# A change to a kernel

A Trainium2 kernel in raw Bass. Each change is traced through the code before it is run; then its result is given, and at the end why.

## The inputs

From the reference program:

~~~python
D_MODEL = 1024
BATCH = 1
SEQ = 1024
DEPTH = 1
DEC_BATCH = 8
DEC_SEQ = 16
PAST_LEN = 2048
CHUNK = 64
Q_BLOCK = 128
HEAD_DIM = 64
N_HEADS_A = 8
N_HEADS_B = 8
WIDTH_A = N_HEADS_A * HEAD_DIM
WIDTH_B = N_HEADS_B * HEAD_DIM
MIX_WIDTH = WIDTH_A + WIDTH_B
IN_DIM = 4 * WIDTH_A + N_HEADS_A + 4 * WIDTH_B
EPS = 1e-6
FORGET_BIAS_INIT = 3.0
kernel_name = "fox_stickbreak_hybrid_stream_step"
_drawn_inputs = setup_inputs
def setup_inputs(seed: int = 0) -> dict:
    key = jax.random.key(seed)
    ks = jax.random.split(key, 16)
    nrm = lambda k, shape: jax.random.normal(k, shape, jnp.float32)
    cache_a = (DEPTH, DEC_BATCH, PAST_LEN, N_HEADS_A, HEAD_DIM)
    cache_b = (DEPTH, DEC_BATCH, PAST_LEN, N_HEADS_B, HEAD_DIM)
    return {
        "x_prompt": nrm(ks[0], (BATCH, SEQ, D_MODEL)),
        "x_sample": nrm(ks[1], (DEC_BATCH, DEC_SEQ, D_MODEL)),
        "cache_fox_k": nrm(ks[2], cache_a),
        "cache_fox_v": nrm(ks[3], cache_a),
        "cache_fox_logf": jax.nn.log_sigmoid(FORGET_BIAS_INIT + nrm(ks[4], (DEPTH, DEC_BATCH, PAST_LEN, N_HEADS_A))),
        "cache_sb_k": nrm(ks[5], cache_b),
        "cache_sb_v": nrm(ks[6], cache_b),
        "norm_g": 1.0 + 0.01 * nrm(ks[7], (DEPTH, D_MODEL)),
        "w_in": nrm(ks[8], (DEPTH, D_MODEL, IN_DIM)) * D_MODEL ** -0.5,
        "b_f": FORGET_BIAS_INIT + 0.1 * nrm(ks[9], (DEPTH, N_HEADS_A)),
        "out_norm_a": 1.0 + 0.01 * nrm(ks[10], (DEPTH, WIDTH_A)),
        "out_norm_b": 1.0 + 0.01 * nrm(ks[11], (DEPTH, WIDTH_B)),
        "w_out": nrm(ks[12], (DEPTH, MIX_WIDTH, D_MODEL)) * MIX_WIDTH ** -0.5,
        "final_norm_g": 1.0 + 0.01 * nrm(ks[13], (D_MODEL,)),
    }
def setup_inputs(seed=0):
    import zlib
    import numpy as np
    out = dict(_drawn_inputs(seed))
    spreads = {}
    factors = {'norm_g': 5.707,
     'out_norm_a': 61.212,
     'out_norm_b': 61.87,
     'final_norm_g': 29.968,
     'cache_fox_logf': 5.071}
    for name, (base, spread) in spreads.items():
        noise = np.random.default_rng([zlib.crc32(name.encode()), seed]).standard_normal(out[name].shape)
        drawn = base * np.exp(spread * noise) if base else spread * noise
        out[name] = __import__('jax').numpy.asarray(drawn.astype(out[name].dtype))
    for name, factor in factors.items():
        out[name] = (out[name] * factor).astype(out[name].dtype)
    return out
~~~

## The kernel

This version passes the check below. Parts that the changes do not touch are left out, as marked.

~~~python
from contextlib import ExitStack
import concourse.bass as bass
from concourse import mybir
F32 = mybir.dt.float32
F32R = mybir.dt.float32r
BF16 = mybir.dt.bfloat16
ALU = mybir.AluOpType
ACT = mybir.ActivationFunctionType
AX = mybir.AxisListType
P = 128
EPS = 1e-6
MASKED = -(2.0 ** 100)
LOWEST = -3.0e38
def build(nc, x_prompt, x_sample, cache_fox_k, cache_fox_v, cache_fox_logf, cache_sb_k, cache_sb_v,
          norm_g, w_in, b_f, out_norm_a, out_norm_b, w_out, final_norm_g,
          y_prompt, y_sample, fk_p, fv_p, ff_p, sk_p, sv_p, fk_s, fv_s, ff_s, sk_s, sv_s, stages=4):
    _, SEQ, D = x_prompt.shape
    _, DB, PAST, H, HD = cache_fox_k.shape
    DS = x_sample.shape[1]
    KD = D // P
    TP = SEQ // P
    T = TP + 1
    TOK = T * P
    W = H * HD
    NPAIR = H // 2
    IN = w_in.shape[2]
    SCALE = HD ** -0.5
    KEYS = PAST + DS
    CH = PAST // 512
    assert (DB * DS, W, KD, TP, CH, H) == (P, 512, 8, 8, 4, 8)
    BLOCK_AT = [0, W, 2 * W, 3 * W + H, 4 * W + H, 5 * W + H, 6 * W + H, 7 * W + H]
    F_AT = 3 * W
    NB = len(BLOCK_AT)
    q_d = nc.dram_tensor("q_scratch", (TOK, 2 * W), F32).ap()
    z_d = nc.dram_tensor("z_scratch", (TOK, 2 * W), F32).ap()
    c_d = nc.dram_tensor("c_scratch", (H, SEQ), F32).ap()
# ... lines 37 to 42 left out
    def rows(ap):
        return ap[0].rearrange("b s h d -> (b s) (h d)")
    fkp, fvp, skp, svp = rows(fk_p), rows(fv_p), rows(sk_p), rows(sv_p)
    fks, fvs, sks, svs = rows(fk_s), rows(fv_s), rows(sk_s), rows(sv_s)
    def block_rows(c, rows, sample):
        kind, g = c % 4, c // 4
        if kind in (0, 3):
            return (z_d if kind else q_d)[rows, g * W:g * W + W]
        at = [[[fkp, fks], [skp, sks]], [[fvp, fvs], [svp, svs]]][kind - 1][g][sample]
        return at if sample else at[rows]
    sems = ExitStack()
    def sem(name):
        return sems.enter_context(nc.semaphore(name))
    def allocator(stack, kind):
        make = nc.sbuf_tensor if kind == "sbuf" else nc.psum_tensor
        return lambda name, shape, dt: stack.enter_context(make(name, shape, dt))
    with sems, ExitStack() as keep:
# ... lines 60 to 78 left out
        m_stat = sb("m_stat", [P, 3, T, 4], F32)
# ... lines 80 to 101 left out
        o_nat = sb_o("o_nat", [P, T, D], F32)
# ... lines 103 to 148 left out
        zt = sb4("zt", [P, 2, D], F32)
# ... lines 150 to 156 left out
        junk = sb4("junk", [P, D], F32)
        four.close()
        bank = allocator(keep, "psum")("bank", [P, 8, 512], F32)
        U, TR = 0, 4
        SC, PTB, PV, MI = 0, 4, 6, 7
        DSC, DNEW, MIX = 4, 6, 7
        def flat(ap):
            return ap.rearrange("p a b -> p (a b)")
# ... lines 165 to 180 left out
        lf_stored, c8_stored = sem("lf_stored"), sem("c8_stored")
        def plain_wait(eng, semaphore, value):
            eng.wait_ge(semaphore, value)
            eng.nop(nofuse=True)
        def x_rows(t):
            return xp_v[t] if t < TP else xs_v
        def sp_project(sp):
            def load_x(t):
                if t >= 2:
                    sp.wait_ge(h_ready, t - 1)
                sp.dma_start(x_in[:, t % 2, :], x_rows(t)).then_inc(x_loaded[t % 2], 16)
            def load_w(c, half):
                if c >= 1:
                    sp.wait_ge(wlo_done, 2 * (c - 1) + half + 1)
                sp.dma_start(w_raw[:, half], w_v[:, half * 4:half * 4 + 4, BLOCK_AT[c]:BLOCK_AT[c] + W]
                             ).then_inc(w_loaded[half], 16)
            def store(c, r, s):
                sp.wait_ge(u_moved, 9 * c + 3 * r + s + 1)
                sample = isinstance(r, int) and 3 * r + s == TP
                sp.dma_start(block_rows(c, bass.ds((3 * r + s) * P, P), sample), u_out[:, s, :]).then_inc(u_stored[s], 16)
            load_x(0)
            sp.dma_start(ng_b[:], norm_g.to_broadcast([P, D])
# ... lines 203 to 241 left out
        def act_project(act):
            def w_split(c, half):
                act.wait_ge(w_loaded[half], 16 * (c + 1))
                if not isinstance(c, int) or c >= 2:
                    act.wait_ge(u_ready, 9 * (c - 1))
                act.activation(w_hi[:, split_parity[0], half * 4:half * 4 + 4, :], w_raw[:, half], ACT.Copy
                               ).then_inc(whi_done, 1)
            split_parity = [0]
            def h_square(t):
                act.wait_ge(x_loaded[t % 2], 16 * (t // 2 + 1))
                if t >= 1:
                    act.wait_ge(htp_ready, 2 * t)
                act.activation(h_nat[:], x_in[:, t % 2, :], ACT.Square, accum_out=stat[:, t:t + 1]).then_inc(sq_done, 1)
            def h_hi(t):
                for b in range(2):
                    act.wait_ge(htp_ready, 2 * t + b + 1)
                    act.activation(hT_hi[:, 4 * b:4 * b + 4, t * P:t * P + P],
                                   bank[:, TR + b, :].rearrange("p (k s) -> p k s", k=4), ACT.Copy
                                   ).then_inc(hhi_done, 1)
            def u_move(c, t):
                act.wait_ge(u_ready, 9 * c + t + 1)
                if not isinstance(c, int) or 9 * c + t >= 3:
                    act.wait_ge(u_stored[t % 3], 16 * (3 * c + t // 3))
                act.activation(u_out[:, t % 3, :], bank[:, U + t % 3, :], ACT.Copy).then_inc(u_moved, 1)
            def block(c, par, split):
                for t in range(T):
                    u_move(c, t)
                    if split and t in (1, 4):
                        split_parity[0] = 1 - par
                        w_split(c + 1, 0 if t == 1 else 1)
# ... lines 272 to 307 left out
            def w_lo_part(c, half, par):
                dve.wait_ge(whi_done, 2 * c + half + 1)
                dve.tensor_tensor(w_lo[:, par, half * 4:half * 4 + 4, :], w_raw[:, half],
                                  w_hi[:, par, half * 4:half * 4 + 4, :].bitcast(F32), ALU.subtract
                                  ).then_inc(wlo_done, 1)
            def h_scale(t):
                dve.wait_ge(sq_done, t + 1)
                dve.tensor_scalar(stat[:, 16 + t:17 + t], stat[:, t:t + 1], 1.0 / D, EPS, ALU.mult, ALU.add
                                  ).then_inc(ms_done, 1)
                dve.wait_ge(rstd_done, t + 1)
                dve.scalar_tensor_tensor(out=h_nat[:], in0=x_in[:, t % 2, :], scalar=stat[:, 32 + t:33 + t],
                                         in1=ng_b[:], op0=ALU.mult, op1=ALU.mult).then_inc(h_ready, 1)
            def h_lo(t):
                for b in range(2):
                    dve.wait_ge(hhi_done, 2 * t + b + 1)
                    dve.tensor_tensor(hT_lo[:, 4 * b:4 * b + 4, t * P:t * P + P],
                                      bank[:, TR + b, :].rearrange("p (k s) -> p k s", k=4),
                                      hT_hi[:, 4 * b:4 * b + 4, t * P:t * P + P].bitcast(F32), ALU.subtract
                                      ).then_inc(hlo_done, 1)
# ... lines 327 to 358 left out
        def pool_project(pool):
            for t in range(T):
                pool.wait_ge(ms_done, t + 1)
                pool.tensor_tensor(stat[:, 32 + t:33 + t], stat[:, 16 + t:17 + t], neghalf[:, 0:1], ALU.pow
                                   ).then_inc(rstd_done, 1)
        def pe_project(pe):
            def h_transpose(t):
                pe.wait_ge(h_ready, t + 1)
                if t >= 1:
                    pe.wait_ge(hlo_done, 2 * t)
                for b in range(2):
                    for k in range(4):
                        mm = pe.transpose(bank[:, TR + b, k * P:k * P + P], h_nat[:, (4 * b + k) * P:(4 * b + k + 1) * P],
                                          ident[:])
                    mm.then_inc(htp_ready, 1)
            def multiply(c, t, par):
                if not isinstance(c, int) or 9 * c + t >= 3:
                    pe.wait_ge(u_moved, 9 * c + t - 2)
                for k in range(KD):
                    for n, (a, b) in enumerate(((hT_hi, w_hi), (hT_hi, w_lo), (hT_lo, w_hi))):
                        mm = pe.matmul(bank[:, U + t % 3, :], a[:, k, t * P:t * P + P], b[:, par, k, :],
                                       start=(k == 0 and n == 0), stop=(k == KD - 1 and n == 2))
                mm.then_inc(u_ready, 1)
            def block(c, par):
                pe.wait_ge(wlo_done, 2 * (c + 1))
                for t in range(T):
                    multiply(c, t, par)
# ... lines 386 to 413 left out
        PREP = [("k", 0, 0), ("k", 0, 1), ("q", 0, 1), ("q", 0, 0), ("k", 1, 0), ("k", 1, 1), ("q", 1, 1), ("q", 1, 0)]
        NU = TP
        TRB = [(TP - u + 1) // 2 for u in range(NU)]
        TRA = [sum(TRB[:u]) for u in range(NU + 1)]
        NTR = TRA[NU]
# ... lines 419 to 431 left out
        def pt_bank(p, u, n, sbg):
            lr = TRA[u] + n
            if sbg:
                return pt_moved_dve, NTR * 2 + NTR * (p - 4) + lr + 1
            return (pt_moved_dve if lr % 2 else pt_moved_act), NTR // 2 * p + lr // 2 + 1
        def sc_view(hh, n):
            return flat(bank[:, SC + 2 * hh:SC + 2 * hh + 2, :])[:, 0:n]
        def sp_prompt(sp):
# ... lines 440 to 444 left out
            def load_twice(dst, src, col, s):
                for hh in range(2):
                    rows_of = src[0:SEQ, bass.ds(col + hh * HD, HD)].rearrange("(t p) d -> p t d", p=P)
                    for half in range(2):
                        sp.dma_start(dst[:, :, hh, half * HD:half * HD + HD], rows_of).then_inc(s, 16)
            def load_qk(p, sbg):
                load_twice(k_nat, skp if sbg else fkp, (p - 4 if sbg else p) * P, k_loaded)
                load_twice(q_nat, q_d, p * P, q_loaded)
            def load_v(p, sbg):
                src = (svp if sbg else fvp)[:, bass.ds((p - 4 if sbg else p) * P, P)]
                sp.dma_start(v_nat[:], src.rearrange("(t p) e -> p t e", p=P)).then_inc(v_loaded, 16)
            load_qk(0, False)
            load_v(0, False)
            def load_c(p):
                row = c_d[bass.ds(2 * p, 2)].rearrange("h s -> (h s)").rearrange("(o n) -> o n", o=1)
                sp.dma_start(flat(c_b), row.to_broadcast([P, 2 * SEQ])).then_inc(cb_loaded, 16)
            load_c(0)
            with nc.allow_non_contiguous_dma(reason="1024 values in all"):
# ... lines 463 to 465 left out
            def next_pair(p, sbg):
                sp.wait_ge(prep_tp, 8 * (p + 1))
                load_qk(p + 1, sbg)
                sp.wait_ge(pv_done, NU * (p + 1))
                load_v(p + 1, sbg)
# ... lines 471 to 484 left out
        def pe_prompt(pe):
# ... lines 486 to 575 left out
            def turn_outputs(p, half):
                pe.wait_ge(ot_moved, 2 * p + half + 1)
                if first_pair(p) and half == 0:
                    pe.wait_ge(sn_moved, 4)
                else:
                    pe.wait_ge(on_done, 2 * p + half)
                for t in range(4):
                    mm = pe.transpose(bank[:, MI, t * P:t * P + P], oT[:, t * P:t * P + P], ident[:])
                mm.then_inc(otr_ready, 1)
# ... lines 585 to 603 left out
            pair(7, True, last=True)
        def wait_unit_free(eng, p, u):
            if u < 2:
                if not first_pair(p):
                    eng.wait_ge(pt_ready, NTR * p)
            else:
                eng.wait_ge(pt_ready, NTR * p + TRA[u - 1])
        def move_pt(eng, p, u, n, sbg):
            i = TP - 1 - u
            lr = TRA[u] + n
            w = 512 if 2 * n + 1 <= i else 256
            eng.wait_ge(pt_ready, NTR * p + lr + 1)
            if n == 0 or not sbg:
                if u > 0 or not first_pair(p):
                    eng.wait_ge(pv_done, NU * p + u)
            return pT[:, n, 0:w], bank[:, PTB + lr % 2, 0:w]
        def act_prompt(act):
            def prep(p):
                for m, (kind, hh, seg) in enumerate(PREP):
                    act.wait_ge(prep_tp, 8 * p + m + 1)
                    if m == 0 and not first_pair(p):
                        act.wait_ge(sc_ready, 16 * p)
                    dst = k_hl if kind == "k" else q_hh
                    act.activation(dst[:, hh, 512 * seg:512 * seg + 512], bank[:, SC + m % 4, :], ACT.Copy
                                   ).then_inc(prep_hi, 1)
            def softmax(p, u):
                n = (TP - u) * P
                if u == 0 and not first_pair(p):
                    act.wait_ge(rinv_done, 2 * p)
                for hh in range(2):
                    act.wait_ge(negmax_ready, 16 * p + 2 * u + hh + 1)
                    x = pr[:, u % 2, hh, 0:n]
                    act.activation(x, x, ACT.Exp, bias=negmax[:, u % 2, hh:hh + 1], scale=SCALE,
                                   accum_out=rowsum[:, TP - 1 - u, hh:hh + 1]).then_inc(pf_ready, 1)
            def sigmoids(p, u):
                n = (TP - u) * P
                wait_unit_free(act, p, u)
                for hh in range(2):
                    act.wait_ge(sc_ready, 16 * p + 2 * u + hh + 1)
                    act.activation(om[:, u % 2, hh, 0:n], sc_view(hh, n), ACT.Sigmoid, scale=-SCALE).then_inc(sig_step, 1)
                    act.activation(pr[:, u % 2, hh, 0:n], sc_view(hh, n), ACT.Sigmoid, scale=SCALE).then_inc(s_moved, 1)
            def move_o(p, half):
                act.wait_ge(pv_done, NU * p + 4 * half + 4)
                if not (first_pair(p) and half == 0):
                    act.wait_ge(otr_ready, 2 * p + half)
                act.activation(oT[:], bank[:, PV, :], ACT.Copy).then_inc(ot_moved, 1)
# ... lines 650 to 669 left out
        def dve_prompt(dve):
# ... lines 671 to 683 left out
            def prep(p):
                for m, (kind, hh, seg) in enumerate(PREP):
                    dve.wait_ge(prep_hi, 8 * p + m + 1)
                    cols = slice(512 * seg, 512 * seg + 512)
                    if kind == "q":
                        dve.tensor_tensor(q_ll[:, hh, cols], bank[:, SC + m % 4, :], q_hh[:, hh, cols].bitcast(F32),
                                          ALU.subtract).then_inc(prep_done, 1)
                    else:
                        dve.tensor_tensor(k_hl[HD:P, hh, cols], bank[HD:P, SC + m % 4, :],
                                          k_hl[HD:P, hh, cols].bitcast(F32), ALU.subtract).then_inc(prep_done, 1)
# ... lines 694 to 707 left out
            def scans(p, u):
                n = (TP - u) * P
                for hh in range(2):
                    dve.wait_ge(s_moved, 16 * p + 2 * u + hh + 1)
                    x = om[:, u % 2, hh, 0:n][:, ::-1]
                    dve.tensor_tensor_scan(x, x, x, 1.0, ALU.mult, ALU.bypass).then_inc(scan_done, 1)
# ... lines 714 to 729 left out
            def pair(p, sbg, last=False):
                for u in range(NU + 1):
                    if u < NU:
                        scans(p, u) if sbg else maxima(p, u)
                    if u >= 1:
                        for n in range(TRB[u - 1]):
                            if sbg or (TRA[u - 1] + n) % 2 == 1:
                                dve.tensor_copy(*move_pt(dve, p, u - 1, n, sbg)).then_inc(pt_moved_dve, 1)
                    if u == 5:
# ... lines 739 to 758 left out
            def pair(p):
                for u in range(NU):
                    n = (TP - u) * P
                    for hh in range(2):
                        pool.wait_ge(scan_done, 16 * (p - 4) + 2 * u + hh + 1)
                        x = pr[:, u % 2, hh, 0:n - 1]
                        pool.tensor_tensor(x, x, om[:, u % 2, hh, 1:n], ALU.mult).then_inc(pb_ready, 1)
# ... lines 766 to 778 left out
        K_IN = [cache_fox_k, cache_sb_k]
        V_IN = [cache_fox_v, cache_sb_v]
        NC1 = CH + 1
        def cache_chunk(cache, b, c):
            return cache[0, bass.ds(b, 1), c * 512:c * 512 + 512].rearrange("o (t p) h d -> p (o t) (h d)", p=P)
        def load_k(sp, n, g, b, c):
            if not (isinstance(n, int) and n == 0):
                sp.wait_ge(kt_ready, 16 * (n - 1) + 4 * c + 4)
            sp.dma_start(k_ring[:, c], cache_chunk(K_IN[g], b, c)).then_inc(kd_loaded[c], 16)
        def sp_decode(sp):
            def load_v(n, g):
                b = n - 8 * g
                for c in range(CH):
                    if isinstance(n, int) and n == 0:
                        if c == 0:
                            sp.wait_ge(chl_ready, 2)
                    else:
                        sp.wait_ge(vd_used, 4 * n - 3 + c)
                    sp.dma_start(v_ring[:, c], cache_chunk(V_IN[g], b, c)).then_inc(vd_loaded[c], 16)
                if not (isinstance(n, int) and n == 0):
                    sp.wait_ge(dpv_done, n)
                sp.dma_start(v_new[:], (svs if g else fvs)[bass.ds(b * DS, DS)]).then_inc(vn_loaded, 16)
            def step(n, gk, gv):
                if gk is not None:
                    for c in range(CH):
                        load_k(sp, n + 1, gk, n + 1 - 8 * gk, c)
                load_v(n, gv)
            step(0, 0, 0)
            with sp.Fori(1, 7) as n:
                step(n, 0, 0)
            step(7, 1, 0)
            with sp.Fori(8, 15) as n:
                step(n, 1, 1)
            step(15, None, 1)
        def decode_steps(eng, logits, outputs):
            logits(0, 0)
            logits(1, 0)
            outputs(0, 0)
            with eng.Fori(2, 8) as n:
                logits(n, 0)
                outputs(n - 1, 0)
            logits(8, 1)
            outputs(7, 0)
            with eng.Fori(9, 16) as n:
                logits(n, 1)
                outputs(n - 1, 1)
            outputs(15, 1)
        def pe_decode(pe):
            def turn_keys(n, c):
                pe.wait_ge(kd_loaded[c], 16 * (n + 1))
                for j in range(NPAIR):
                    if c or not (isinstance(n, int) and n == 0):
                        pe.wait_ge(kt_moved_dve if j % 2 else kt_moved_act, 8 * n + 2 * (c - 1) + j // 2 + 1)
                    for t in range(4):
                        mm = pe.transpose(bank[:, j, t * P:t * P + P], k_ring[:, c, t, j * P:j * P + P], ident[:])
                    mm.then_inc(kt_ready, 1)
            def dot(n, c, g):
                out = bank[:, DSC + c % 2, :] if c < CH else bank[:, DNEW, 0:DS]
                cols = slice(c * 512, c * 512 + 512) if c < CH else slice(PAST, KEYS)
                if c == 0:
                    pe.wait_ge(cur_ready, 3 * n + 3 if g == 0 else 8 + 2 * n + 2)
                    if isinstance(n, int) and n == 0:
                        pe.wait_ge(chl_ready, 2)
                if c < CH:
                    if c >= 2:
                        pe.wait_ge(dsc_moved, NC1 * n + c - 1)
                    elif not (isinstance(n, int) and n == 0):
                        pe.wait_ge(dsc_moved, NC1 * n - 2 + c - 1)
                    pe.wait_ge(kt_moved_act, 8 * n + 2 * c + 2)
# ... lines 848 to 857 left out
            def logits(n, g):
                turn_keys(n, 0)
                turn_keys(n, 1)
                dot(n, 0, g)
                turn_keys(n, 2)
                dot(n, 1, g)
                turn_keys(n, 3)
                for c in range(2, NC1):
                    dot(n, c, g)
            def outputs(m, g):
                pe.wait_ge(dps_ready if g else dpf_ready, m + 1 - 8 * g)
                last = isinstance(m, int) and m == 15
                pe.wait_ge(kt_moved_act, 8 * m + (8 if last else 16))
                pe.wait_ge(kt_moved_dve, 8 * m + (8 if last else 16))
# ... lines 872 to 877 left out
                pe.transpose(bank[0:DS, DNEW, P:2 * P], d_p[:, PAST:KEYS], ident[:]).then_inc(dpt_ready, 1)
                if isinstance(m, int) and m == 0:
                    pe.wait_ge(on_done, 2 * 2 * NPAIR)
                else:
# ... lines 882 to 899 left out
            decode_steps(pe, logits, outputs)
        def key_move(eng, n, c, j):
            eng.wait_ge(kt_ready, 16 * n + 4 * c + j + 1)
            if c >= 2:
                eng.wait_ge(dsc_ready, NC1 * n + c - 1)
            elif not (isinstance(n, int) and n == 0):
                eng.wait_ge(dsc_ready, NC1 * n - 2 + c)
            return kT[:, c % 2, j, :], bank[:, j, :]
        def logit_bank(c):
            return bank[:, DSC + c % 2, :] if c < CH else bank[:, DNEW, 0:DS]
        def logit_cols(c):
            return slice(c * 512, c * 512 + 512) if c < CH else slice(PAST, KEYS)
        def is_first(n):
            return isinstance(n, int) and n == 0
        def act_decode(act):
            act.wait_ge(otr_ready, 4 * NPAIR)
            def keys(n, c):
                for j in (0, 2):
                    act.activation(*key_move(act, n, c, j), ACT.Copy).then_inc(kt_moved_act, 1)
            def sigmoids(n, c):
                act.wait_ge(dsc_ready, NC1 * n + c + 1)
                if c == 0:
                    if isinstance(n, int):
                        act.wait_ge(dpf_ready, 8)
                    else:
                        act.wait_ge(dps_ready, n - 8)
                act.activation(d_om[:, logit_cols(c)], logit_bank(c), ACT.Sigmoid, scale=-SCALE).then_inc(dsig_step, 1)
                act.activation(d_s[:, logit_cols(c)], logit_bank(c), ACT.Sigmoid, scale=SCALE).then_inc(dsc_moved, 1)
            def logits(n, g):
# ... lines 929 to 939 left out
                else:
                    act.wait_ge(dneg_ready, n + 1)
                    if not is_first(n):
                        act.wait_ge(dinv_done, n)
                        act.wait_ge(dpt_ready, NC1 * n)
                    act.activation(d_p[:], d_s[:], ACT.Exp, bias=d_neg[:, 0:1], scale=SCALE, accum_out=d_sum[:]
                                   ).then_inc(dpf_ready, 1)
            decode_steps(act, logits, lambda m, g: None)
        def dve_decode(dve):
# ... lines 949 to 953 left out
            def keys(n, c):
                for j in (1, 3):
                    dve.tensor_copy(*key_move(dve, n, c, j)).then_inc(kt_moved_dve, 1)
            def maxima(n, c):
                if c == 0 and not is_first(n):
                    dve.wait_ge(dpf_ready, n)
                plain_wait(dve, dsc_ready, NC1 * n + c + 1)
                w = 512 if c < CH else DS
                dve.tensor_tensor_reduce(d_s[:, logit_cols(c)], logit_bank(c), zero[:, 0:1].to_broadcast([P, w]),
                                         1.0, LOWEST, ALU.add, ALU.max, d_max[:, c:c + 1]).then_inc(dsc_moved, 1)
# ... lines 964 to 979 left out
            def outputs(m, g):
                if g == 0:
                    dve.wait_ge(dpf_ready, m + 1)
                    if not is_first(m):
                        dve.wait_ge(od_moved, m)
                    dve.reciprocal(d_inv[:], d_sum[:]).then_inc(dinv_done, 1)
                for c in range(NC1):
                    dve.wait_ge(dpt_ready, NC1 * m + c + 1)
                    if c == 0 and not is_first(m):
                        dve.wait_ge(dpv_done, m)
                    if c < CH:
# ... lines 991 to 993 left out
                n = m + 1
                if not isinstance(n, int) or n < 16:
                    if g == 1 or (isinstance(m, int) and m == 7):
                        scan(n)
                dve.wait_ge(dpv_done, m + 1)
                if not is_first(m):
                    dve.wait_ge(dotr_ready, m)
                if g == 0:
# ... lines 1002 to 1006 left out
                for hh in range(2):
                    part = slice(hh * HD, hh * HD + HD)
                    src = bank[part, MIX, P:2 * P].rearrange("p (j h s) -> p j h s", j=NPAIR, h=2)[:, :, hh, :]
                    mv = dve.tensor_copy(oT_s[part, g, :, bass.ds((m - 8 * g) * DS, DS)], src)
                mv.then_inc(dot_moved, 1)
            def scan(n):
                dve.wait_ge(dsc_moved, NC1 * n + NC1)
                x = d_om[:, ::-1]
                dve.tensor_tensor_scan(x, x, x, 1.0, ALU.mult, ALU.bypass).then_inc(dscan_done, 1)
            decode_steps(dve, logits, outputs)
        def pool_decode(pool):
            pool.wait_ge(otr_ready, 4 * NPAIR)
            pool.wait_ge(sn_moved, 4)
            def current(n, g):
                b = n - 8 * g
                if not is_first(n):
                    pool.wait_ge(dsc_ready, NC1 * n)
                pool.tensor_copy(q_cur[:], qs[:, g, bass.ds(b, 1)].rearrange("p o j m -> p (o j) m")).then_inc(cur_ready, 1)
                pool.tensor_copy(kn_cur[:], kns[:, g, :, bass.ds(b * DS, DS)]).then_inc(cur_ready, 1)
                if g == 0:
                    pool.tensor_copy(pick_cur[:], pickf[:, bass.ds(b, 1)].rearrange("p o m -> p (o m)")).then_inc(cur_ready, 1)
            def product(n):
                pool.wait_ge(dscan_done, n - 7)
                pool.wait_ge(dpt_ready, NC1 * n)
                pool.tensor_tensor(d_p[:, 0:KEYS - 1], d_s[:, 0:KEYS - 1], d_om[:, 1:KEYS], ALU.mult).then_inc(dps_ready, 1)
# ... lines 1032 to 1042 left out
        wr_loaded = [sem(f"wr_loaded{c}") for c in range(4)]
        wohi_done, wolo_done = sem("wohi_done"), sem("wolo_done")
        z_loaded, xm_loaded = [sem("z_loaded0"), sem("z_loaded1")], [sem("xm_loaded0"), sem("xm_loaded1")]
        so_ready, so_moved = sem("so_ready"), sem("so_moved")
        msq_done, mms_done, mroot_done = sem("msq_done"), sem("mms_done"), sem("mroot_done")
        sg_done, zg_done, zs_done = sem("sg_done"), sem("zg_done"), sem("zs_done")
        y_ready, ytp_ready, yhi_done, ylo_done = sem("y_ready"), sem("ytp_ready"), sem("yhi_done"), sem("ylo_done")
        m_ready, xo_done, xsq_done, xms_done, xroot_done = (
            sem("m_ready"), sem("xo_done"), sem("xsq_done"), sem("xms_done"), sem("xroot_done"))
        yo_done, y_stored = sem("yo_done"), sem("y_stored")
        w_in_ring = k_ring[:, :, :, :].rearrange("p a b c -> p (a b c)").rearrange("p (k e) -> p k e", k=KD)
        OB = 2
        def sp_merge(sp):
            for c in range(4):
                sp.wait_ge(kt_ready, 16 * 16)
                sp.dma_start(w_in_ring[:, 2 * c:2 * c + 2, :], wo_v[:, 2 * c:2 * c + 2, :]).then_inc(wr_loaded[c], 16)
            sp.wait_ge(dot_moved, 16)
            sp.wait_ge(so_moved, 2)
            sp.dma_start(gn_b[:, 0:W], out_norm_a.to_broadcast([P, W])).then_inc(b_loaded, 16)
            sp.dma_start(gn_b[:, W:D], out_norm_b.to_broadcast([P, W])).then_inc(b_loaded, 16)
            sp.dma_start(fg_b[:], final_norm_g.rearrange("(o d) -> o d", o=1).to_broadcast([P, D])).then_inc(b_loaded, 16)
            def load(t, par):
                if not isinstance(t, int) or t >= 2:
                    sp.wait_ge(y_ready, 2 * (t - 1))
                    sp.wait_ge(xo_done, t - 1)
                sp.dma_start(zt[:, par], z_d[bass.ds(t * P, P)]).then_inc(z_loaded[par], 16)
                src = xs_v if isinstance(t, int) and t == TP else x_prompt[0, bass.ds(t * P, P)]
                sp.dma_start(xt[:, par], src).then_inc(xm_loaded[par], 16)
            def store(t):
                sp.wait_ge(yo_done, t + 1)
                dst = ys_v if isinstance(t, int) and t == TP else y_prompt[0, bass.ds(t * P, P)]
                sp.dma_start(dst, o_nat[:, bass.ds(t, 1)].rearrange("p o d -> p (o d)")).then_inc(y_stored, 16)
            load(0, 0)
            load(1, 1)
            with sp.Fori(1, TP // 2) as t2:
                for par in range(2):
                    load(2 * t2 + par, par)
                    store(2 * t2 + par - 2)
            load(TP, 0)
            for t in range(TP - 2, T):
                store(t)
            sp.wait_ge(y_stored, 16 * T)
        def act_merge(act):
            for c in range(4):
                act.wait_ge(wr_loaded[c], 16)
                if c == 0:
                    act.wait_ge(dps_ready, 8)
                act.activation(wo_hi[:, 2 * c:2 * c + 2, :], w_in_ring[:, 2 * c:2 * c + 2, :], ACT.Copy).then_inc(wohi_done, 1)
            act.wait_ge(so_moved, 2)
            def front(t, par):
                for g in range(2):
                    if not is_first(t) or g:
                        act.wait_ge(msq_done, 2 * t + g)
                    if g == 0 and not is_first(t) and not (isinstance(t, int) and t == 1):
                        act.wait_ge(xsq_done, t - 1)
                    act.activation(junk[:, g * W:g * W + W], o_nat[:, bass.ds(t, 1), g * W:g * W + W].rearrange("p o d -> p (o d)"),
                                   ACT.Square, accum_out=m_stat[:, 0, bass.ds(t, 1), g:g + 1].rearrange("p o d -> p (o d)")
                                   ).then_inc(msq_done, 1)
                act.wait_ge(z_loaded[par], 16 * ((t - par) // 2 + 1) if isinstance(t, int) else half_count(t, par))
                if not is_first(t):
                    act.wait_ge(zs_done, t)
                act.activation(sg[:], zt[:, par], ACT.Sigmoid).then_inc(sg_done, 1)
                for b in range(2):
                    act.wait_ge(ytp_ready, 2 * t + b + 1)
                    if b == 0 and not (isinstance(t, int) and t < 2):
                        act.wait_ge(m_ready, 2 * (t - 1))
                    act.activation(yT_hi[:, par, 4 * b:4 * b + 4, :], bank[:, b, :].rearrange("p (k s) -> p k s", k=4),
                                   ACT.Copy).then_inc(yhi_done, 1)
            def back(t, par):
                act.wait_ge(xo_done, t + 1)
                act.wait_ge(msq_done, 2 * (t + 2) if not (isinstance(t, int) and t == TP) else 2 * T)
                if not is_first(t):
                    act.wait_ge(xsq_done, t)
                act.activation(junk[:], o_nat[:, bass.ds(t, 1)].rearrange("p o d -> p (o d)"), ACT.Square,
                               accum_out=m_stat[:, 0, bass.ds(t, 1), 2:3].rearrange("p o d -> p (o d)")).then_inc(xsq_done, 1)
            merge_order(act, front, back)
        def merge_order(eng, front, back):
            front(0, 0)
            front(1, 1)
            back(0, 0)
            front(2, 0)
            back(1, 1)
            with eng.Fori(1, TP // 2) as t2:
                half[0] = t2
                front(2 * t2 + 1, 1)
                back(2 * t2, 0)
                front(2 * t2 + 2, 0)
                back(2 * t2 + 1, 1)
            back(TP, 0)
        half = [None]
        def half_count(t, par):
            return 16 * (half[0] + (1 if par else 2))
        def loads_of(t, par):
            return 16 * ((t - par) // 2 + 1) if isinstance(t, int) else half_count(t, par)
        def row(ap, t):
            return ap[:, bass.ds(t, 1)].rearrange("p o d -> p (o d)")
        def dve_merge(dve):
            for c in range(4):
                dve.wait_ge(wohi_done, c + 1)
                dve.tensor_tensor(wo_lo[:, 2 * c:2 * c + 2, :], w_in_ring[:, 2 * c:2 * c + 2, :],
                                  wo_hi[:, 2 * c:2 * c + 2, :].bitcast(F32), ALU.subtract).then_inc(wolo_done, 1)
            for g in range(2):
                dve.wait_ge(so_ready, g + 1)
                dve.tensor_copy(o_nat[:, TP, g * W:g * W + W], bank[:, g, :]).then_inc(so_moved, 1)
            def front(t, par):
                dve.wait_ge(msq_done, 2 * t + 2)
                dve.tensor_scalar(row(m_stat[:, 1, :, 0:2], t), row(m_stat[:, 0, :, 0:2], t), 1.0 / W, EPS, ALU.mult, ALU.add
                                  ).then_inc(mms_done, 1)
                dve.wait_ge(mroot_done, t + 1)
                dve.wait_ge(zs_done, t + 1)
                if not is_first(t):
                    dve.wait_ge(ytp_ready, 2 * t)
                for g in range(2):
                    dve.scalar_tensor_tensor(out=yg[:, g * W:g * W + W], in0=row(o_nat[:, :, g * W:g * W + W], t),
                                             scalar=row(m_stat[:, 2, :, g:g + 1], t), in1=zt[:, par, g * W:g * W + W],
                                             op0=ALU.mult, op1=ALU.mult).then_inc(y_ready, 1)
                for b in range(2):
                    dve.wait_ge(yhi_done, 2 * t + b + 1)
                    dve.tensor_tensor(yT_lo[:, par, 4 * b:4 * b + 4, :], bank[:, b, :].rearrange("p (k s) -> p k s", k=4),
                                      yT_hi[:, par, 4 * b:4 * b + 4, :].bitcast(F32), ALU.subtract).then_inc(ylo_done, 1)
            def back(t, par):
                dve.wait_ge(m_ready, 2 * t + 2)
                dve.wait_ge(xm_loaded[par], loads_of(t, par) if isinstance(t, int) else 16 * (half[0] + 1))
                dve.tensor_tensor(row(o_nat, t), flat(bank[:, OB + 2 * par:OB + 2 * par + 2, :]), xt[:, par], ALU.add
                                  ).then_inc(xo_done, 1)
                dve.wait_ge(xsq_done, t + 1)
                dve.tensor_scalar(row(m_stat[:, 1, :, 2:3], t), row(m_stat[:, 0, :, 2:3], t), 1.0 / D, EPS, ALU.mult, ALU.add
                                  ).then_inc(xms_done, 1)
                dve.wait_ge(xroot_done, t + 1)
                dve.scalar_tensor_tensor(out=row(o_nat, t), in0=row(o_nat, t), scalar=row(m_stat[:, 2, :, 2:3], t),
                                         in1=fg_b[:], op0=ALU.mult, op1=ALU.mult).then_inc(yo_done, 1)
            dve.wait_ge(b_loaded, 48)
            merge_order(dve, front, back)
        def pool_merge(pool):
            pool.wait_ge(b_loaded, 48)
            def front(t, par):
                pool.wait_ge(mms_done, t + 1)
                pool.tensor_tensor(row(m_stat[:, 2, :, 0:2], t), row(m_stat[:, 1, :, 0:2], t), neghalf[:, 0:2], ALU.pow
                                   ).then_inc(mroot_done, 1)
                pool.wait_ge(sg_done, t + 1)
                pool.tensor_tensor(zt[:, par], zt[:, par], gn_b[:], ALU.mult).then_inc(zg_done, 1)
                pool.wait_ge(zg_done, t + 1)
                pool.tensor_tensor(zt[:, par], zt[:, par], sg[:], ALU.mult).then_inc(zs_done, 1)
            def back(t, par):
                pool.wait_ge(xms_done, t + 1)
                pool.tensor_tensor(row(m_stat[:, 2, :, 2:3], t), row(m_stat[:, 1, :, 2:3], t), neghalf[:, 0:1], ALU.pow
                                   ).then_inc(xroot_done, 1)
            merge_order(pool, front, back)
        def pe_merge(pe):
            pe.wait_ge(dot_moved, 16)
            for g in range(2):
                for j in range(NPAIR):
                    mm = pe.transpose(bank[:, g, j * P:j * P + P], oT_s[:, g, j, :], ident[:])
                mm.then_inc(so_ready, 1)
            def front(t, par):
                pe.wait_ge(y_ready, 2 * t + 2)
                if is_first(t):
                    pe.wait_ge(so_moved, 2)
                else:
                    pe.wait_ge(ylo_done, 2 * t)
                for b in range(2):
                    for k in range(4):
                        mm = pe.transpose(bank[:, b, k * P:k * P + P], yg[:, (4 * b + k) * P:(4 * b + k) * P + P], ident[:])
                    mm.then_inc(ytp_ready, 1)
            def back(t, par):
                pe.wait_ge(ylo_done, 2 * t + 2)
                if not (isinstance(t, int) and t < 2):
                    pe.wait_ge(xo_done, t - 1)
                if is_first(t):
                    pe.wait_ge(wolo_done, 4)
                for half_ in range(2):
                    cols = slice(half_ * W, half_ * W + W)
                    for k in range(KD):
                        for n, (a, b) in enumerate(((yT_hi, wo_hi), (yT_hi, wo_lo), (yT_lo, wo_hi))):
                            mm = pe.matmul(bank[:, OB + 2 * par + half_, :], a[:, par, k, :], b[:, k, cols],
                                           start=(k == 0 and n == 0), stop=(k == KD - 1 and n == 2))
                    mm.then_inc(m_ready, 1)
            merge_order(pe, front, back)
        block_ = keep.enter_context(nc.Block())
        @block_.gpsimd
        def _(pool):
            pool.memset(ident[:], 0.0).then_inc(pool_step, 1)
            pool.memset(neghalf[:], -0.5).then_inc(pool_step, 1)
            pool.wait_ge(pool_step, 2)
            pool.affine_select(out=ident[:], in_=ident[:], compare_op=ALU.not_equal, fill=1.0, base=0,
                               pattern=[[-1, P]], channel_multiplier=1).then_inc(consts, 1)
            pool.memset(identb[:], 0.0).then_inc(pool_step, 1)
            pool.memset(mask[0][:], 0.0).then_inc(pool_step, 1)
            pool.memset(mask[1][:], 0.0).then_inc(pool_step, 1)
            pool.memset(tselb[:], 0.0).then_inc(pool_step, 1)
            pool.memset(zero[:], 0.0).then_inc(pool_step, 1)
            pool.memset(pickf[:], 0.0).then_inc(pool_step, 1)
            pool.wait_ge(pool_step, 8)
            pool.affine_select(out=identb[:], in_=identb[:], compare_op=ALU.not_equal, fill=1.0, base=0,
                               pattern=[[-1, P]], channel_multiplier=1).then_inc(consts, 1)
            for g in range(2):
                pool.affine_select(out=mask[g][:], in_=mask[g][:], compare_op=ALU.is_ge, fill=MASKED, base=-g,
                                   pattern=[[-1, P]], channel_multiplier=1).then_inc(consts, 1)
            pool.affine_select(out=tselb[:].rearrange("p (h t) -> p h t", h=H), in_=tselb[:].rearrange("p (h t) -> p h t", h=H),
                               compare_op=ALU.not_equal, fill=1.0, base=0, pattern=[[0, H], [-1, DS]],
                               channel_multiplier=1).then_inc(consts, 1)
            pick = pickf[:].rearrange("p b (h t) -> p b h t", h=H)
            for half in range(2):
                pool.affine_select(out=pick, in_=pick, compare_op=ALU.not_equal, fill=1.0, base=-DB * H * half,
                                   pattern=[[-H, DB], [-1, H], [0, DS]], channel_multiplier=1).then_inc(consts, 1)
                pool.wait_ge(consts, 6 + half)
            pool_project(pool)
            if stages >= 2:
                pool.memset(qs[:], 0.0).then_inc(qs_zero, 1)
                pool_prompt(pool)
            if stages >= 3:
                pool_decode(pool)
            if stages >= 4:
                pool_merge(pool)
        @block_.sync
        def _(sp):
            sp_project(sp)
            if stages >= 2:
                sp_prompt(sp)
            if stages >= 3:
                sp_decode(sp)
            if stages >= 4:
                sp_merge(sp)
        @block_.scalar
        def _(act):
            act_project(act)
            if stages >= 2:
                act_prompt(act)
            if stages >= 3:
                act_decode(act)
            if stages >= 4:
                act_merge(act)
        @block_.vector
        def _(dve):
            dve_project(dve)
            if stages >= 2:
                dve_prompt(dve)
            if stages >= 3:
                dve_decode(dve)
            if stages >= 4:
                dve_merge(dve)
        @block_.tensor
        def _(pe):
            pe_project(pe)
            if stages >= 2:
                pe.wait_ge(consts, 7)
                pe_prompt(pe)
            if stages >= 3:
                pe_decode(pe)
            if stages >= 4:
                pe_merge(pe)
_INS = ["x_prompt", "x_sample", "cache_fox_k", "cache_fox_v", "cache_fox_logf", "cache_sb_k", "cache_sb_v",
        "norm_g", "w_in", "b_f", "out_norm_a", "out_norm_b", "w_out", "final_norm_g"]
def kernel(**inputs):
# ... lines 1297 to 1301 left out
    for name in _INS:
        a = np.ascontiguousarray(inputs[name])
        arrays[f"in_{name}"] = a
        args.append(nc.dram_tensor(f"in_{name}", a.shape, mybir.dt.from_np(a.dtype), kind="ExternalInput").ap())
# ... lines 1306 to 1309 left out
    for i, shape in enumerate(shapes):
        args.append(nc.dram_tensor(f"out_{i}", shape, F32, kind="ExternalOutput").ap())
    build(nc, *args)
    r = run_bass_kernel_spmd(nc, [arrays], core_ids=[0])
    return tuple(r.results[0][f"out_{i}"] for i in range(len(shapes)))
~~~

## The check

Each version is built for the chip and then run in the instruction-level simulator with its race detector on. The run must end, and the outputs must be finite and agree with the reference within bounds. A version can fail by a data race, a semaphore race, a deadlock, NaN or inf, wrong values, a read of memory that it has not written, or a refusal by the build. The simulator fills memory that was never written with NaN and refuses most reads of bytes that still belong to an earlier tile. The race detector takes semaphore waits and drains, with what follows from them, as order. Queue order serves between TensorE's matmuls and transposes, except in the row-tile case below; on another engine it does not order a compute instruction's write after an earlier compute instruction's read, whatever the distance. It also counts as data races, when nothing orders them, two engines on one PSUM bank and 32-partition quadrant, reads included; two matmuls from different row tiles of one tiling mode into one bank and quadrant; and two Pool instructions in which different Q7 cores both read or both write the same 16 partitions, the cores being counted from each operand's start partition. A wait on an engine's compute instruction covers its earlier compute instructions. Most reads of SBUF or PSUM bytes last written under another tensor's name are refused, padding included.

## Change 1, to the kernel above

~~~diff
--- before.py
+++ after.py
@@ -1061,24 +1061,30 @@
             sp.dma_start(gn_b[:, 0:W], out_norm_a.to_broadcast([P, W])).then_inc(b_loaded, 16)
             sp.dma_start(gn_b[:, W:D], out_norm_b.to_broadcast([P, W])).then_inc(b_loaded, 16)
             sp.dma_start(fg_b[:], final_norm_g.rearrange("(o d) -> o d", o=1).to_broadcast([P, D])).then_inc(b_loaded, 16)
-            def load(t, par):
+            def load_z(t, par):
                 if not isinstance(t, int) or t >= 2:
                     sp.wait_ge(y_ready, 2 * (t - 1))
+                sp.dma_start(zt[:, par], z_d[bass.ds(t * P, P)]).then_inc(z_loaded[par], 16)
+            def load_x(t, par):
+                if not isinstance(t, int) or t >= 2:
                     sp.wait_ge(xo_done, t - 1)
-                sp.dma_start(zt[:, par], z_d[bass.ds(t * P, P)]).then_inc(z_loaded[par], 16)
                 src = xs_v if isinstance(t, int) and t == TP else x_prompt[0, bass.ds(t * P, P)]
                 sp.dma_start(xt[:, par], src).then_inc(xm_loaded[par], 16)
             def store(t):
                 sp.wait_ge(yo_done, t + 1)
                 dst = ys_v if isinstance(t, int) and t == TP else y_prompt[0, bass.ds(t * P, P)]
                 sp.dma_start(dst, o_nat[:, bass.ds(t, 1)].rearrange("p o d -> p (o d)")).then_inc(y_stored, 16)
-            load(0, 0)
-            load(1, 1)
+            load_z(0, 0)
+            load_z(1, 1)
+            load_x(0, 0)
+            load_x(1, 1)
+            load_z(2, 0)
             with sp.Fori(1, TP // 2) as t2:
                 for par in range(2):
-                    load(2 * t2 + par, par)
+                    load_z(2 * t2 + par + 1, 1 - par)
+                    load_x(2 * t2 + par, par)
                     store(2 * t2 + par - 2)
-            load(TP, 0)
+            load_x(TP, 0)
             for t in range(TP - 2, T):
                 store(t)
             sp.wait_ge(y_stored, 16 * T)
@@ -1090,15 +1096,14 @@
                 act.activation(wo_hi[:, 2 * c:2 * c + 2, :], w_in_ring[:, 2 * c:2 * c + 2, :], ACT.Copy).then_inc(wohi_done, 1)
             act.wait_ge(so_moved, 2)
             def front(t, par):
+                if not is_first(t):
+                    act.wait_ge(msq_done, 2 * t)
+                if not (isinstance(t, int) and t < 3):
+                    act.wait_ge(xsq_done, t - 2)
                 for g in range(2):
-                    if not is_first(t) or g:
-                        act.wait_ge(msq_done, 2 * t + g)
-                    if g == 0 and not is_first(t) and not (isinstance(t, int) and t == 1):
-                        act.wait_ge(xsq_done, t - 1)
-                    act.activation(junk[:, g * W:g * W + W], o_nat[:, bass.ds(t, 1), g * W:g * W + W].rearrange("p o d -> p (o d)"),
-                                   ACT.Square, accum_out=m_stat[:, 0, bass.ds(t, 1), g:g + 1].rearrange("p o d -> p (o d)")
-                                   ).then_inc(msq_done, 1)
-                act.wait_ge(z_loaded[par], 16 * ((t - par) // 2 + 1) if isinstance(t, int) else half_count(t, par))
+                    act.activation(junk[:, g * W:g * W + W], row(o_nat[:, :, g * W:g * W + W], t), ACT.Square,
+                                   accum_out=row(m_stat[:, 0, :, g:g + 1], t)).then_inc(msq_done, 1)
+                act.wait_ge(z_loaded[par], front_loads(t, par))
                 if not is_first(t):
                     act.wait_ge(zs_done, t)
                 act.activation(sg[:], zt[:, par], ACT.Sigmoid).then_inc(sg_done, 1)
@@ -1110,30 +1115,29 @@
                                    ACT.Copy).then_inc(yhi_done, 1)
             def back(t, par):
                 act.wait_ge(xo_done, t + 1)
-                act.wait_ge(msq_done, 2 * (t + 2) if not (isinstance(t, int) and t == TP) else 2 * T)
-                if not is_first(t):
-                    act.wait_ge(xsq_done, t)
-                act.activation(junk[:], o_nat[:, bass.ds(t, 1)].rearrange("p o d -> p (o d)"), ACT.Square,
-                               accum_out=m_stat[:, 0, bass.ds(t, 1), 2:3].rearrange("p o d -> p (o d)")).then_inc(xsq_done, 1)
+                act.wait_ge(msq_done, min(2 * (t + 3), 2 * T) if isinstance(t, int) else 2 * (t + 3))
+                act.activation(junk[:], row(o_nat, t), ACT.Square, accum_out=row(m_stat[:, 0, :, 2:3], t)
+                               ).then_inc(xsq_done, 1)
             merge_order(act, front, back)
-        def merge_order(eng, front, back):
-            front(0, 0)
-            front(1, 1)
-            back(0, 0)
-            front(2, 0)
-            back(1, 1)
+        def merge_order(eng, front, back, lag=1):
+            def step(t, par):
+                if not isinstance(t, int) or t < T:
+                    front(t, par)
+                if not isinstance(t, int) or t > lag:
+                    back(t - 1 - lag, (par + 1 + lag) % 2)
+            for t in range(3):
+                step(t, t % 2)
             with eng.Fori(1, TP // 2) as t2:
                 half[0] = t2
-                front(2 * t2 + 1, 1)
-                back(2 * t2, 0)
-                front(2 * t2 + 2, 0)
-                back(2 * t2 + 1, 1)
-            back(TP, 0)
+                step(2 * t2 + 1, 1)
+                step(2 * t2 + 2, 0)
+            for t in range(T, T + 1 + lag):
+                step(t, t % 2)
         half = [None]
-        def half_count(t, par):
-            return 16 * (half[0] + (1 if par else 2))
-        def loads_of(t, par):
-            return 16 * ((t - par) // 2 + 1) if isinstance(t, int) else half_count(t, par)
+        def front_loads(t, par):
+            return 16 * (t // 2 + 1) if isinstance(t, int) else 16 * (half[0] + (1 if par else 2))
+        def back_loads(t, par):
+            return 16 * (t // 2 + 1) if isinstance(t, int) else 16 * (half[0] + (0 if par else 1))
         def row(ap, t):
             return ap[:, bass.ds(t, 1)].rearrange("p o d -> p (o d)")
         def dve_merge(dve):
@@ -1162,7 +1166,7 @@
                                       yT_hi[:, par, 4 * b:4 * b + 4, :].bitcast(F32), ALU.subtract).then_inc(ylo_done, 1)
             def back(t, par):
                 dve.wait_ge(m_ready, 2 * t + 2)
-                dve.wait_ge(xm_loaded[par], loads_of(t, par) if isinstance(t, int) else 16 * (half[0] + 1))
+                dve.wait_ge(xm_loaded[par], back_loads(t, par))
                 dve.tensor_tensor(row(o_nat, t), flat(bank[:, OB + 2 * par:OB + 2 * par + 2, :]), xt[:, par], ALU.add
                                   ).then_inc(xo_done, 1)
                 dve.wait_ge(xsq_done, t + 1)
@@ -1217,7 +1221,7 @@
                             mm = pe.matmul(bank[:, OB + 2 * par + half_, :], a[:, par, k, :], b[:, k, cols],
                                            start=(k == 0 and n == 0), stop=(k == KD - 1 and n == 2))
                     mm.then_inc(m_ready, 1)
-            merge_order(pe, front, back)
+            merge_order(pe, front, back, lag=0)
         block_ = keep.enter_context(nc.Block())
         @block_.gpsimd
         def _(pool):
~~~

### Trace

1. Hunks in order.
 - `sp_merge`: `load` splits into `load_z` (`zt`, `z_loaded`, waits `y_ready`) and `load_x` (`xt`, `xm_loaded`, waits `xo_done`). z runs one tile ahead of x.
 - `act_merge.front`: waits on `msq_done` and `xsq_done` move ahead of the g loop, and the wait between the two squares goes. It touches `junk`, `m_stat` and `o_nat`; the z count comes from `front_loads`.
 - `act_merge.back`: `msq_done` rises to 2(t+3), and the wait `xsq_done, t` goes.
 - `merge_order`: gains `lag` and `step`.
 - `front_loads` and `back_loads` replace `half_count` and `loads_of`.
 - DVE `back` uses `back_loads`. PE passes `lag=0`.

2. Order produced by `step`.
 - With lag 1: t=0 gives F0; t=1 gives F1 (1 > 1 is false); t=2 gives F2, B0 with par (0+2)%2=0.
 - Fori(1,4) gives t2=1: F3, B1 (par 1), F4, B2 (par 0); t2=2: F5, B3, F6, B4; t2=3: F7, B5, F8, B6.
 - The tail t=9,10 gives B7 (par 1) and B8 (par 0), with no fronts since `t < T` is false.
 - With lag 0: F0, F1, B0, F2, B1, then F3, B2, F4, B3 up to F8, B7, and the tail t=9 gives B8 with par (1+1)%2=0.
 - Each front and back occurs once, with parity t%2. PE keeps its old order; ACT, DVE and Pool run backs one step later.

3. Load counts.
 - `front_loads`: F3 at t2=1 wants 16·2=32 on par 1 (z1, z3). F4 wants 16·3=48 on par 0 (z0, z2, z4). F8 at t2=3 wants 16·5=80, the fifth even load. F0 to F2 want 16, 16, 32.
 - `back_loads`: B1 at t2=1 is 16·(1+0)=16; B2 is 32; B5 at t2=3 is 48; B6 is 64; B7 as an integer is 64; B8 is 80.
 - All agree with the loads issued. `half[0]` is set inside each engine's own Fori before `step` uses it.

4. Can two DMAs in flight share one semaphore, which the Trainium skill warns lets partial counts satisfy a wait? z2 waits `y_ready` 2, after DVE F0, which waited `zs_done` 1, then `sg_done` 1, then `z_loaded[0]` 16. x2 waits `xo_done` 1, issued after DVE waited `xm_loaded[0]` 16. Each ring slot has one load outstanding, so no such overlap exists.

5. Does dropping `xo_done` from the z load leave `zt` exposed?
 - `load_z(t)` overwrites the slot of t-2 after `y_ready` 2(t-1), which is both halves of front t-2.
 - The other users of that slot are the ACT sigmoid, waited for through `sg_done`, and the two Pool products, waited for through `zs_done`; DVE waits on the latter before reading.
 - Every reader and writer of the old tile precedes the load. `load_x(t)` keeps `xo_done` t-1, covering the read in B(t-2).
 - The z index reaches 2·3+1+1=8, rows 1024 to 1151 of 1152. The x index in the loop ends at 7, and x8 uses `xs_v`.

6. SP deadlock.
 - Queue: z0, z1, x0, x1, z2; z3 (y 4), x2 (xo 1), store0 (yo 1), z4 (y 6), x3 (xo 2), store1, z5 (y 8), and so on; z7 (y 12), x6 (xo 5), store4, z8 (y 14), x7 (xo 6), store5; x8 (xo 7), stores 6 to 8.
 - B0 now follows F2, which needs z2, issued before store0. F3 needs z3, also before store0.
 - In the steady state z(t) sits behind store(t-4) and so needs B(t-4). F(t) comes after B(t-3), so that is already past. z8 needs B4, and F8 comes after B5.
 - x(t) needs B(t-2), earlier than B(t). The queue advances.

7. Cross-engine deadlock.
 - PE B0 needs `ylo_done` 2 from DVE F0. PE F2 needs `y_ready` 6 and `ylo_done` 4. ACT F2 needs `ytp_ready` 5 and `m_ready` 2; PE issues B0 before F2.
 - DVE B0 needs `m_ready` 2, `xsq_done` 1 (ACT B0 after ACT F2, waiting `msq_done` 6, exactly the six squares issued) and `xroot_done` 1 (Pool B0 after Pool F2).
 - Middle trip: ACT F5 wants `m_ready` 8, that is PE B3, which precedes PE F5. PE B4 wants `xo_done` 3, DVE B2; PE reaches it after F5, and DVE F5 follows B2.
 - Last: PE B7 wants `xo_done` 6 (DVE B5, before F8); PE B8 wants 7 (B6), which needs `m_ready` 14 from PE B6, issued earlier. No cycle appears.

8. `junk` on ACT, which needs semaphore order.
 - F(t) writes both halves. The preceding writers are F(t-1), covered by `msq_done` 2t, and B(t-3), covered by `xsq_done` t-2. F3 waits 1 and F8 waits 6; F0 to F2 have no earlier back.
 - Between g=0 and g=1 the wait is gone, but columns 0:512 and 512:1024 are disjoint, as are `m_stat` columns 0 and 1.
 - B(t) waits 2(t+3): B1 waits 8 and B6 waits 18, each exactly the squares already issued. B7 and B8 cap at 18.

9. B7 follows B6 with no front between, and B8 follows B7. Are these two full `junk` writes unordered now that `xsq_done, t` is gone? ACT B7 waits `xo_done` 8. DVE's add with that increment comes after DVE B6's `dve.wait_ge(xsq_done, t + 1)`, which is 7. So ACT B6's increment precedes the DVE add, which precedes ACT B7. B8 has the same chain through `xsq_done` 8 and `xo_done` 9. The order follows from waits, which the detector accepts.

10. Buffers that relied on DVE doing B(t-2) before F(t).
 - `yT_lo[par]` in F2 overwrites what PE B0 reads. DVE waits `yhi_done` 5; the ACT copy behind it waited `m_ready` 2(t-1)=2. Closed, and in general for F(t) through the same line.
 - `yT_hi` uses that wait directly. `yg` waits `ytp_ready` 2t. `sg` waits `zs_done` t.
 - `o_nat` row t: the B(t) add waits `m_ready` 2t+2, behind `y_ready` 2t+2, so the front reads are complete, and ACT's squares precede DVE F(t). The in-place scale waits `xsq_done` t+1.

11. PSUM: PE F(t) writes banks 0 and 1 after `ylo_done` 2t, which follows ACT's reads too. PE B(t) writes banks 2+2par and 3+2par after `xo_done` t-1, the DVE read of B(t-2). No bank has two engines at once.

12. Build: `row(o_nat[:, :, g * W:g * W + W], t)` and the `m_stat` form already occur in DVE and Pool. The helpers are defined before `act_merge` is called. The minimum index 2·1-1=1 stays in range. No allocation changes. No printed line still calls the removed names; the parts left out are not judged.

13. Weighing: the riskiest access is ACT B7's write of `junk` straight after B6, closed by `xsq_done` 7 inside DVE B6 ahead of `xo_done` 8. Next is `yT_lo`, closed by ACT's `m_ready` wait. Counts, rings and queues agree throughout, so the forecast is a pass.

Verdict before the run: it passes the check (chance of passing: 91 in 100).

### Result

The version passed the check.

## Why change 1 passed

A near version deadlocked:

~~~text
DeadlockException: Deadlock detected!
simulate(): machine quiescent with 8 timeline(s) still parked — deadlock:
  Core 0: ACT waits for SP, SP waits for DVE, DVE waits for PL, PL waits for ACT.
  The program has branches, so an instruction said to be still to come may never run.
  Core 0: ACT is stuck at I-2366 (EventSemaphore, just before kernel.py:1103): z_loaded0 (Sem205) is 16 and must be >= 32. SP I-1166 (DMACopy, kernel.py:1068) would add 16, but comes 1 instruction after I-8958, where SP is stuck; 1 more instruction would add to it.
[cut]
~~~

From that version to this one:

~~~diff
--- before.py
+++ after.py
@@ -1062,9 +1062,11 @@
             sp.dma_start(gn_b[:, W:D], out_norm_b.to_broadcast([P, W])).then_inc(b_loaded, 16)
             sp.dma_start(fg_b[:], final_norm_g.rearrange("(o d) -> o d", o=1).to_broadcast([P, D])).then_inc(b_loaded, 16)
-            def load(t, par):
+            def load_z(t, par):
                 if not isinstance(t, int) or t >= 2:
                     sp.wait_ge(y_ready, 2 * (t - 1))
+                sp.dma_start(zt[:, par], z_d[bass.ds(t * P, P)]).then_inc(z_loaded[par], 16)
+            def load_x(t, par):
+                if not isinstance(t, int) or t >= 2:
                     sp.wait_ge(xo_done, t - 1)
-                sp.dma_start(zt[:, par], z_d[bass.ds(t * P, P)]).then_inc(z_loaded[par], 16)
                 src = xs_v if isinstance(t, int) and t == TP else x_prompt[0, bass.ds(t * P, P)]
                 sp.dma_start(xt[:, par], src).then_inc(xm_loaded[par], 16)
@@ -1073,11 +1075,15 @@
                 dst = ys_v if isinstance(t, int) and t == TP else y_prompt[0, bass.ds(t * P, P)]
                 sp.dma_start(dst, o_nat[:, bass.ds(t, 1)].rearrange("p o d -> p (o d)")).then_inc(y_stored, 16)
-            load(0, 0)
-            load(1, 1)
+            load_z(0, 0)
+            load_z(1, 1)
+            load_x(0, 0)
+            load_x(1, 1)
+            load_z(2, 0)
             with sp.Fori(1, TP // 2) as t2:
                 for par in range(2):
-                    load(2 * t2 + par, par)
+                    load_z(2 * t2 + par + 1, 1 - par)
+                    load_x(2 * t2 + par, par)
                     store(2 * t2 + par - 2)
-            load(TP, 0)
+            load_x(TP, 0)
             for t in range(TP - 2, T):
                 store(t)
~~~

The easiest place to break was the load of z for tile 2. With `lag=1` ACT, DVE and Pool run `front(2)` before `back(0)`, so z2 must not wait for `back(0)`. In this version `load_z` waits only `sp.wait_ge(y_ready, 2 * (t - 1))`, which for t=2 is 2 and comes from DVE `front(0)`. `load_z(2, 0)` is queued ahead of the loop, and the wait on `xo_done` sits in `load_x`.

The near version's single `load` held `sp.wait_ge(xo_done, t - 1)` in front of the z copy. For tile 2 it needs `xo_done` 1, which DVE gives in `back(0)`, after its `front(2)`. The message shows the result: ACT wants `z_loaded0` at 32 and it is 16, and SP is stuck one instruction before the copy. ACT waits for SP and SP for DVE. DVE waits for Pool, likely at `zs_done` 3, and Pool for ACT, likely at `sg_done` 3; the message does not name those two waits. The rule comes from the code: in-order queues whose waits form a cycle never advance.

The other risk, ACT's `back(7)` overwriting `junk` after `back(6)`, is ordered by DVE's `xsq_done` 7 wait in `back(6)`, ahead of the add that brings `xo_done` to 8.

On a chip. No chip run of this version is shown, and a pass in the simulator leaves that open.

The trace in hindsight. The forecast was right. Step 6 decided it: it traced z2 ahead of the wait for `xo_done` 1, which `back(0)` gives, the very order that the near version lacks. Step 9 closed the `junk` order at the tail, the other real risk.

Among the numbers tested: `front_loads` 32, 48 and 80; `back_loads` 16, 32, 48, 64, 64 and 80; `msq_done` 6, 8 and 18; PE's `xo_done` 6 and 7; the last z index 8. Step 12 rested partly on left-out lines for any other use of the removed names; the pass settles that doubt for the build.

To carry over. When a pipeline's back stage is moved a step later, check for each load whether its wait, or one queued ahead of it on the same engine, needs a back stage that now comes after the front stage the load feeds.
